# A change to a kernel

A Trainium2 kernel in raw Bass. Each change is traced through the code before it is run; then its result is given, and at the end why.

## The inputs

From the reference program:

~~~python
D_MODEL = 1024
BATCH = 1
SEQ = 256
DEPTH = 2
HEAD_DIM = 64
N_TOK_HEADS = 12
N_KV_HEADS = 3
GQA_GROUP = N_TOK_HEADS // N_KV_HEADS
N_MEM_HEADS = 4
N_MEM = 256
Q_W = N_TOK_HEADS * HEAD_DIM
KV_W = N_KV_HEADS * HEAD_DIM
QM_W = N_MEM_HEADS * HEAD_DIM
IN_W = Q_W + 2 * KV_W + QM_W
MIX_WIDTH = Q_W + QM_W
D_FF = -(-8 * D_MODEL // (3 * 256)) * 256
N_MIXERS = 3
BLOCK = 128
A_RADIUS = 128
C_GROUPS = ((128, 1), (512, 4), (2048, 16))
ROPE_THETA = 500000.0
ROPE_DIMS = HEAD_DIM // 4
AXIAL_THETA = 10000.0
GRID_W = 64
EPS = 1e-6
N_A = (DEPTH + 2) // N_MIXERS
N_B = (DEPTH + 1) // N_MIXERS
ATTN_SCALE = HEAD_DIM ** -0.5
Q_BLOCK = 128
D_FF_2 = 2816
NEG_BIG = -1e30
FORCE_SCORE = 1e9
A_HEADS = 6
A_Q_RANK = 192
A_KV_RANK = 128
A_NOPE = 64
A_ROPE = 32
A_V = 64
B_HEADS = 6
B_KV_GROUPS = 2
B_HPG = B_HEADS // B_KV_GROUPS
B_DH = 64
B_ROT = B_DH // 4
CMP_LEN = 32
CMP_STRIDE = 16
SLC_LEN = 64
SLC_TOPN = 16
WINDOW = 512
C_HEADS = 4
C_DH = 32
C_ROT = C_DH // 4
def setup_inputs(seed=0):
    out = dict(first_inputs(seed))
    for name, value in second_inputs(seed + 1).items():
        if name != "x":
            out[name + "_2"] = value
    return out
def setup_inputs(seed=0):
    import zlib
    import numpy as np
    out = dict(_drawn_inputs(seed))
    spreads = {}
    factors = {'mem_norm_g': 4.317,
     'attn_sink': 8.0,
     'qk_norm_g': 8.0,
     'g_ffn_pre': 2.711,
     'g_ffn_post': 3.699,
     'ffn1_norm_2': 8.0,
     'mix_norm_2': 7.398,
     'mla_q_norm_2': 8.0,
     'mla_kv_norm_2': 8.0,
     'nsa_pe_k_2': 8.0,
     'nsa_pe_v_2': 6.298,
     'nsa_phi_k1_2': 4.716,
     'nsa_phi_k2_2': 4.316,
     'diff_lq1_2': 8.0,
     'diff_lk1_2': 8.0,
     'diff_lq2_2': 8.0,
     'diff_lk2_2': 8.0,
     'diff_sub_norm_2': 55.524,
     'ffn2_norm_2': 8.0,
     'final_norm_2': 8.262}
    for name, (base, spread) in spreads.items():
        noise = np.random.default_rng([zlib.crc32(name.encode()), seed]).standard_normal(out[name].shape)
        drawn = base * np.exp(spread * noise) if base else spread * noise
        out[name] = jnp.asarray(drawn.astype(out[name].dtype))
    for name, factor in factors.items():
        out[name] = (out[name] * factor).astype(out[name].dtype)
    return out
~~~

## The kernel

This version passes the check below. Parts that the changes do not touch are left out, as marked.

~~~python
from contextlib import ExitStack
import concourse.bass as bass
from concourse import mybir
import numpy as np
F32 = mybir.dt.float32
F32R = mybir.dt.float32r
BF16 = mybir.dt.bfloat16
I32 = mybir.dt.int32
ALU = mybir.AluOpType
ACT = mybir.ActivationFunctionType
AX = mybir.AxisListType
P = 128
# ... lines 13 to 42 left out
FULL, CAUSAL, BAND = "full", "causal", "band"
# ... lines 44 to 74 left out
        self.name, self.sem, self.noted, self.n = name, sem, noted, 0
# ... lines 76 to 79 left out
    def at(self, key):
        return self.noted.get((self.name, key), 1)
class Unit:
    def __init__(self, q, k, first, end, value):
        self.q, self.k, self.first, self.end, self.value = q, k, first, end, value
# ... lines 85 to 176 left out
def build(nc, a, noted):
    with ExitStack() as ctx:
# ... lines 179 to 254 left out
        bank = [pair[i // 2][:, 512 * (i % 2):512 * (i % 2 + 1)] for i in range(4)] + [
            ctx.enter_context(nc.psum_tensor(f"bank{i}", [P, 512], F32)) for i in range(4, 8)]
# ... lines 257 to 274 left out
        def columns(w, first):
            return w[:, bass.ds(first, 256)].rearrange("(c p) n -> p c n", p=P)
        def rows(w, first):
            return w[bass.ds(first, 256), :].rearrange("(m p) n -> p m n", p=P)
        def plan_projection(w, parts):
            for first, _ in parts:
                units.append(columns(w, first))
# ... lines 282 to 291 left out
        for l in range(2):
            plan_projection(a["w_mem_kv"][l], ((0, 256), (256, 256)))
            for first, n in GROUPS1:
                for r in range(2):
                    units.append(a["w_in"][l][512 * r:512 * (r + 1), first:first + n]
# ... lines 297 to 340 left out
        rows_ready, turned, turned_hi, turned_lo = (
            sig(n) for n in ("rows_ready", "turned", "turned_hi", "turned_lo"))
# ... lines 343 to 363 left out
        def slot(i, first, last, lo=0, hi=SEQ):
            src, at = slot_home(i)
            return src[first:last, (i - at) * SEQ + lo:(i - at) * SEQ + hi]
# ... lines 367 to 374 left out
        def window_slots(w):
            src, first = slot_home(w.slot)
            at = (w.slot - first) * SEQ
# ... lines 378 to 450 left out
        def _(pool):
# ... lines 452 to 535 left out
            for l in range(2):
                norm(9 + 3 * l)
                if l:
                    pool.wait_ge(turned_lo.sem, turned_lo.at(("o2", 0, 7)))
# ... lines 540 to 587 left out
        def _(act):
# ... lines 589 to 608 left out
            def turn_hi(name, j, to=xt, used=None):
                for p in range(4):
# ... lines 611 to 613 left out
                    for e in range(2):
                        c = 2 * p + e
                        act.activation(hi_half(to, c), TURN[p][:, SEQ * e:SEQ * (e + 1)], ACT.Copy,
                                       scale=gain_t(j, c))\
                           .then_inc(turned_hi.sem, turned_hi.mark((name, p)))
            def projection(u0, parts, col0, k0, j, after=None, home=None):
                n = norm_column(j)
                factor = [rstd[:, n + t:n + t + 1] for t in range(NT)]
                for k, (first, new) in enumerate(parts):
# ... lines 623 to 628 left out
                    col = col0 + first + 256 - new
# ... lines 630 to 635 left out
            def first_group(u0, l, g, between=()):
                n = norm_column(1 + 4 * l)
                first, width = GROUPS1[g]
# ... lines 639 to 649 left out
                for t in range(NT):
                    act.activation(proj[:, t, first:first + width], group_bank(g, t)[:, 0:width], ACT.Copy,
# ... lines 652 to 672 left out
            def ffn(f):
# ... lines 674 to 678 left out
                def group(g, p, first=False):
                    if not first:
# ... lines 681 to 713 left out
            def attend(part, l, hooks={}, last_group=None):
# ... lines 715 to 735 left out
                for n in range(N + 3):
# ... lines 737 to 767 left out
                    if n >= 3 and part.pairs[n - 3].closes:
# ... lines 769 to 773 left out
                        else:
                            act.activation(hi_half(xt, c), O_B[:, 0:SEQ], ACT.Copy)\
                               .then_inc(turned_hi.sem, turned_hi.mark((OUT[second], l, c)))
# ... lines 777 to 839 left out
            for l in range(2):
# ... lines 841 to 882 left out
                    copy_windows(SECOND, l, f"latent k {k}")
                def last_queries():
                    copy_windows(SECOND, l, "q 2")
                def diff_windows():
                    latent_keys()
                    copy_windows(SECOND, l, "diff q")
                    copy_windows(SECOND, l, "diff k")
                def hidden_exp():
                    act.wait_ge(prep_ready.sem, prep_ready.at(("cmp", l)))
                    act.activation(hid_e[:, :], hid_e[:, :], ACT.Exp)\
                       .then_inc(small_act.sem, small_act.mark(("cmp", l)))
                def back_out(c):
                    act.wait_ge(small_mm.sem, small_mm.at(("back", l, c)))
                    src = QT_B[:, 0:SEQ]
                    act.activation(junk[:, 512:768], src, ACT.Square)\
                       .then_inc(task_out_a.sem, task_out_a.mark())
                    act.activation(diff_r[:, :], src, ACT.Copy)\
                       .then_inc(task_out_a.sem, task_out_a.mark((l, "back", c)))
                def forth_out(c):
                    act.wait_ge(small_mm.sem, small_mm.at(("forth", l, c)))
                    act.activation(hi_half(xt, c), QT_B[:, 0:SEQ], ACT.Copy)\
                       .then_inc(turned_hi.sem, turned_hi.mark(("o2", l, c)))
                def compressed_exp():
                    act.wait_ge(prep_ready.sem, prep_ready.at(("s_cmp", l)))
                    act.activation(s_cmp[:, 0:180], s_cmp[:, 0:180], ACT.Exp)\
                       .then_inc(small_act.sem, small_act.mark(("s_cmp", l)))
                if l == 0:
                    act.wait_ge(pool_order.sem, pool_order.at("zero2"))
                projection(u, UNITS2, 0, 1, 10 + 3 * l,
                           {1: latent_squares, 2: lambdas, 4: latent_queries, 5: diff_windows,
                            6: lambda: latent_windows(0), 7: last_queries, 8: gates})
                u += 9
                attend(SECOND, l, {(2, "between"): [lambda: copy_windows(SECOND, l, "latent q 4")],
                                   (4, "mid"): [hidden_exp], (5, "mid"): [lambda: back_out(6)],
                                   (8, "mid"): [lambda: forth_out(6), compressed_exp],
                                   (11, "last"): [lambda: back_out(7)], (13, "mid"): [lambda: forth_out(7)]})
                out_projection(u)
                u += 4
                turn_hi(("ffn2", l), 11 + 3 * l, used=u)
                squares_of(x, 11 + 3 * l)
                ffn(3 + 2 * l)
                u += 3 * NG
            c = norm_column(15)
            def final_squares(t, b):
                act.wait_ge(prep_ready.sem, prep_ready.at(("rows", "final", t, b)))
                act.wait_ge(squares.sem, squares.n)
                act.activation(junk[:, 0:512], x[:, t, 512 * b:512 * (b + 1)], ACT.Square,
                               accum_out=sumsq[:, 16 + 2 * t + b:17 + 2 * t + b])\
                   .then_inc(squares.sem, squares.mark(("final", t, b)))
            def final_scale(t):
                act.wait_ge(rows_ready.sem, rows_ready.at(("gained", t, 0)))
                act.wait_ge(rstd_ready.sem, rstd_ready.at(("norm", 15, t)))
                act.activation(final_rows(t, 0), final_rows(t, 0), ACT.Copy, scale=rstd[:, c + t:c + t + 1])\
                   .then_inc(final_a.sem, final_a.mark((t, 0)))
            final_squares(0, 0)
            final_squares(0, 1)
            final_squares(1, 0)
            final_scale(0)
            final_squares(1, 1)
            final_scale(1)
            act.wait_ge(final_a.sem, final_a.at((1, 0)))
            act.dma_start(final_out(1, 0), final_rows(1, 0)).then_inc(out_stored, 16)
        @block.vector
        def _(dve):
            def link(ins, signal=dve_order, key=None):
                ins.then_inc(signal.sem, signal.mark(key))
                dve.wait_ge(signal.sem, signal.n)
            def split_lo(u, i=0):
                s = u % RING
                dve.wait_ge(hi_ready, u + 1 + 6 * i)
                dve.tensor_tensor(w_lo[s][:, 0:filled(u)], raw[s][:, 0:filled(u)],
                                  w_hi[s][:, 0:filled(u)].bitcast(F32), ALU.subtract)\
                   .then_inc(lo_ready, 1)
            def lo_piece(u, i):
                s, cols = u % RING, slice(512 * i, 512 * (i + 1))
                if i == 0:
                    dve.wait_ge(hi_ready, u + 1)
                ins = dve.tensor_tensor(w_lo[s][:, cols], raw[s][:, cols], w_hi[s][:, cols].bitcast(F32),
                                        ALU.subtract)
                if i == 3:
# ... lines 963 to 971 stand in the diff
                           .then_inc(turned_lo.sem, turned_lo.mark((name, p)))
            def projection(u0, n, prepare=None):
                for k in range(n):
                    if prepare and k:
                        dve.wait_ge(proj_out.sem, proj_out.at(("unit", u0 + k - 1)))
                        prepare(k - 1)
                    if u0 + k + AHEAD < TOTAL:
                        split_lo(u0 + k + AHEAD)
                if prepare:
                    dve.wait_ge(proj_out.sem, proj_out.at(("unit", u0 + n - 1)))
                    prepare(n - 1)
            def sum_squares(parts, j, t):
                n = norm_column(j)
                link(dve.tensor_reduce(sumsq[:, n + t:n + t + 1],
                                       sumsq[:, 16 + parts * t:16 + parts * (t + 1)], AX.X, ALU.add),
                     head_squares, ("norm", j, t))
            def add_norm(j, following, t):
                dve.wait_ge(rstd_ready.sem, rstd_ready.at(("norm", j, t)))
                n = norm_column(j)
                for p in range(4):
                    xs = x[:, t, 256 * p:256 * (p + 1)]
                    dve.scalar_tensor_tensor(xs, osm[:, t, 256 * p:256 * (p + 1)],
                                             rstd[:, n + t:n + t + 1], xs, ALU.mult, ALU.add)\
                       .then_inc(prep_ready.sem, prep_ready.mark(("rows", following, p, t)))
            def ffn(f):
                u0, _, _, _, last = ffns[f]
                base = NG * f
                def add_cross(g, p):
                    dve.wait_ge(gate_cross, base + g + 1)
                    dve.tensor_tensor(by_m(gate_sum[p]), main_half(G_B), by_m(gate_sum[p]), ALU.add)\
                       .then_inc(gate_summed, 1)
                def gates(g, p, first=False):
                    if not first:
                        add_cross(g, p)
                    dve.wait_ge(gate_summed, base + g + 1)
                    dve.tensor_tensor(by_m(hid[p]), by_m(gate_sum[p]),
                                      rstd_rows.unsqueeze(1).to_broadcast([P, 2, SEQ]), ALU.mult)\
                       .then_inc(gates_ready, 1)
                def group(g, p):
                    dve.wait_ge(up_cross, base + g + 1)
                    dve.tensor_tensor(by_m(up_sum[p]), main_half(U_B), by_m(up_sum[p]), ALU.add)\
                       .then_inc(up_summed, 1)
                    dve.wait_ge(silu_ready, base + g + 1)
                    dve.wait_ge(up_summed, base + g + 1)
                    dve.tensor_tensor(hid[p][:, :], act_g[p][:, :], up_sum[p][:, :], ALU.mult)\
                       .then_inc(hidden_ready, 1)
                    dve.wait_ge(hidden_hi, base + g + 1)
                    dve.tensor_tensor(hid_lo[p][:, :], hid[p][:, :], hid_hi[p][:, :].bitcast(F32),
                                      ALU.subtract).then_inc(hidden_lo, 1)
                n = norm_column(norm_of(f))
                dve.wait_ge(rstd_ready.sem, rstd_ready.at(("norm", norm_of(f))))
                for t in range(NT):
                    link(dve.tensor_scalar(rstd_diag[:, P * t:P * (t + 1)], ident, rstd[:, n + t:n + t + 1],
                                           None, ALU.mult), prep_ready, ("diagonal", f))
                link(dve.tensor_scalar(half_rstd[:, :], rstd[:, n:n + 2], 0.5, None, ALU.mult))
                split_lo(u0 + 2)
                add_cross(0, 0)
                split_lo(u0 + 3)
                dve.wait_ge(small_mm.sem, small_mm.at(("rstd rows", f)))
                link(dve.tensor_copy(rstd_rows, ACC[0][:, 0:SEQ]), prep_ready, ("rstd rows", f))
                gates(0, 0, True)
                group(0, 0)
                split_lo(u0 + 4)
                gates(1, 1)
                split_lo(u0 + 5)
                group(1, 1)
                split_lo(u0 + 6)
                with dve.Fori(0, 4) as i:
                    for j in range(2):
                        split_lo(u0 + 7 + 3 * j, i)
                        gates(2 * i + j + 2, j)
                        split_lo(u0 + 8 + 3 * j, i)
                        group(2 * i + j + 2, j)
                        split_lo(u0 + 9 + 3 * j, i)
                split_lo(u0 + 31)
                gates(10, 0)
                split_lo(u0 + 32)
                group(10, 0)
                if not last:
                    split_lo(u0 + 33)
# ... lines 1052 to 1147 left out
            def chunk_lo(key, c, src):
                dve.wait_ge(turned_hi.sem, turned_hi.at(key))
                dve.tensor_tensor(lo_half(xt, c), src[:, 0:SEQ], hi_half(xt, c).bitcast(F32), ALU.subtract)\
                   .then_inc(turned_lo.sem, turned_lo.mark(key))
# ... lines 1152 to 1204 left out
            for l in range(2):
# ... lines 1206 to 1228 left out
                def norm_heads(name, first=0, last=7):
# ... lines 1230 to 1247 left out
                    for i in range(first, last):
# ... lines 1249 to 1342 left out
            for l in range(2):
# ... lines 1344 to 1441 left out
                def compressed_out():
                    dve.wait_ge(small_mm.sem, small_mm.at(("cmp2", l)))
                    k3 = k_cmp[:, :].rearrange("p (i u n) -> p i u n", u=2, n=N_CMP)
                    for u, g, first, count in ((0, 0, 0, 2), (0, 1, 2, 1), (1, 0, 0, 1), (1, 1, 1, 2)):
                        rows_ = slice(HD * u, HD * (u + 1))
                        dve.tensor_copy(k3[rows_, first:first + count, u, :],
# ... lines 1448 to 1546 left out
        def _(pe):
# ... lines 1548 to 1550 left out
            def turn_piece(name, p, src=x, landed=None):
# ... lines 1552 to 1555 left out
                if name == ("mix", 0):
                    pe.wait_ge(turned_lo.sem, turned_lo.at(("mem", p)))
# ... lines 1558 to 1574 left out
                            last = pe.transpose(TURN[p][:, SEQ * e + P * t:SEQ * e + P * (t + 1)],
                                                x[:, t, P * c:P * (c + 1)], ident)
                        if t:
                            last.then_inc(turned.sem, turned.mark((name, p)))
            def turn(name, src=x, landed=None):
                for p in range(4):
                    turn_piece(name, p, src, landed)
            def three(out, hi, lo, w_h, w_l, first, last):
                pe.matmul(out, hi, w_h, start=first, stop=False)
                pe.matmul(out, lo, w_h, start=False, stop=False)
                return pe.matmul(out, hi, w_l, start=False, stop=last)
            def first_unit(out):
                for t in range(NT):
                    o = out[:, 256 * t:256 * (t + 1)]
                    if t == 0:
                        pe.wait_ge(hi_ready, 1)
                    for c in range(KC):
                        if t == 0 and c % 2 == 0:
                            pe.wait_ge(turned_hi.sem, turned_hi.at(("mem", c // 2)))
                        pe.matmul(o, xt_chunk(t, hi_half(memt, c)), w_hi[0][:, 256 * c:256 * (c + 1)],
                                  start=(c == 0), stop=False)
                    for c in range(KC):
                        if t == 0 and c % 2 == 0:
                            pe.wait_ge(turned_lo.sem, turned_lo.at(("mem", c // 2)))
                        pe.matmul(o, xt_chunk(t, lo_half(memt, c)), w_hi[0][:, 256 * c:256 * (c + 1)],
                                  start=False, stop=False)
                    if t == 0:
                        pe.wait_ge(lo_ready, 1)
                    for c in range(KC):
                        last = pe.matmul(o, xt_chunk(t, hi_half(memt, c)), w_lo[0][:, 256 * c:256 * (c + 1)],
                                         start=False, stop=(c == KC - 1))
                last.then_inc(unit_used, 1)
            def projection(u0, n, k0, src=xt, seq=0, pieces=None, before=None, banks=None):
                order = range(KC)
                for k in range(n):
                    s = (u0 + k) % RING
                    if before and k in before:
                        before[k]()
                    if u0 + k == 0:
                        first_unit(ACC[k0 % 4])
                        continue
                    pe.wait_ge(lo_ready, u0 + k + 1)
                    if seq + k >= 4:
                        pe.wait_ge(proj_out.sem, proj_out.at(("unit", u0 + k - 4)))
                    for t in range(NT):
                        for c in order:
                            if pieces and k == 0 and t == 0 and c % 2 == 0:
                                pe.wait_ge(turned_lo.sem, turned_lo.at((pieces, c // 2)))
                            out = (banks or ACC)[(k0 + k) % 4]
                            last = three(out[:, 256 * t:256 * (t + 1)],
                                         xt_chunk(t, hi_half(src, c)), xt_chunk(t, lo_half(src, c)),
                                         w_hi[s][:, 256 * c:256 * (c + 1)], w_lo[s][:, 256 * c:256 * (c + 1)],
                                         c == order[0], c == order[-1])
                    last.then_inc(unit_used, 1)
            def first_projection(u0, pieces, units_, windows):
                for k in units_:
                    s, g, r = (u0 + k) % RING, k // 2, k % 2
                    n = GROUPS1[g][1]
                    if k in windows:
                        windows[k]()
                    pe.wait_ge(lo_ready, u0 + k + 1)
                    if g and r == 0:
                        pe.wait_ge(proj_out.sem, proj_out.at(("unit", u0 + 1 if g == 2 else u0 - 1)))
                    for c in range(4):
                        if g == 0 and c % 2 == 0:
                            pe.wait_ge(turned_lo.sem, turned_lo.at((pieces, 2 * r + c // 2)))
                        for i, (x_part, w_part) in enumerate(((hi_half, w_hi), (lo_half, w_hi), (hi_half, w_lo))):
                            for t in range(NT):
                                last = pe.matmul(group_bank(g, t)[:, 0:n],
                                                 xt_chunk(t, x_part(xt, 4 * r + c)),
                                                 w_part[s][:, n * c:n * (c + 1)],
                                                 start=(r == 0 and c == 0 and i == 0),
                                                 stop=(r == 1 and c == 3 and i == 2))
                    last.then_inc(unit_used, 1)
            def ffn(f, pieces):
                u0 = ffns[f][0]
                base = NG * f
                def wide(u, i, out, first=False):
                    s = u % RING
                    pe.wait_ge(hi_ready, u + 1 + 6 * i)
# ... lines 1655 to 1662 stand in the diff
                    for c in range(KC):
                        for m in range(2):
                            last = pe.matmul(out[:, 512 * m + SEQ:512 * (m + 1)], w[1][:, c, P * m:P * (m + 1)],
                                             hi_half(xt, c), start=False, stop=(c == KC - 1))
                    return last
                def gate_up(u, i, g):
                    pe.wait_ge(gate_summed, base + g)
                    wide(u, i, G_B).then_inc(unit_used, 1)
                    pe.wait_ge(up_summed, base + g)
                    wide(u + 1, i, U_B).then_inc(unit_used, 1)
                def down(u, i, g, p, first, last_group):
                    s = u % RING
                    pe.wait_ge(lo_ready, u + 1 + 6 * i)
                    pe.wait_ge(hidden_lo, base + g + 1)
                    for i1 in range(2):
                        for i2 in range(NT):
                            t, b = (i1, i2) if last_group and f in (0, 1, 5) else (i2, i1)
                            for m in range(2):
                                lo = SEQ * m + P * t
                                last = three(ACC[2 * t + b][:, :], hid_hi[p][:, lo:lo + P],
                                             hid_lo[p][:, lo:lo + P],
                                             w_hi[s][:, D * m + 512 * b:D * m + 512 * (b + 1)],
                                             w_lo[s][:, D * m + 512 * b:D * m + 512 * (b + 1)],
                                             first and m == 0, last_group and m == 1)
                            if last_group and f == 5 and i1 + i2 < 2:
                                last.then_inc(quarter_used, 1)
                        if last_group and f < 5 and i1 == 0:
                            last.then_inc(half_used, 1)
                    last.then_inc(unit_used, 1)
                wide(u0, 0, G_B, True).then_inc(unit_used, 1)
                wide(u0 + 1, 0, U_B).then_inc(unit_used, 1)
                pe.wait_ge(prep_ready.sem, prep_ready.at(("diagonal", f)))
                pe.matmul(ACC[0][:, 0:SEQ], ones[:, :], rstd_diag, start=True, stop=True)\
                  .then_inc(small_mm.sem, small_mm.mark(("rstd rows", f)))
                gate_up(u0 + 2, 0, 1)
                pe.wait_ge(prep_ready.sem, prep_ready.at(("rstd rows", f)))
                down(u0 + 4, 0, 0, 0, True, False)
                with pe.Fori(0, 4) as i:
                    for j in range(2):
                        gate_up(u0 + 5 + 3 * j, i, 2 * i + j + 2)
                        down(u0 + 7 + 3 * j, i, 2 * i + j + 1, 1 - j, False, False)
                gate_up(u0 + 29, 0, 10)
                down(u0 + 31, 0, 9, 1, False, False)
                down(u0 + 32, 0, 10, 0, False, True)
            def bank_free(part, l, task):
                prev = part.before(task)
                if prev is None:
                    return
                if prev[0] == "windows":
                    sgn = heads_out[part.windows[prev[1]].by]
                    pe.wait_ge(sgn.sem, sgn.at((l, part is SECOND, prev[1])))
                elif prev[0] == "back":
                    pe.wait_ge(task_out_a.sem, task_out_a.at((l, *prev)))
                elif prev[0] == "forth":
                    pe.wait_ge(turned_lo.sem, turned_lo.at(("o2", l, prev[1])))
                else:
                    pe.wait_ge(task_out_v.sem, task_out_v.at((l, *prev)))
            def turn_windows(part, l, name, ready=()):
                w = part.windows[name]
                if name not in part.early and name not in part.opening:
                    bank_free(part, l, ("windows", name))
                elif name in part.early and part.early.index(name) >= 4:
                    prev = part.early[part.early.index(name) - 4]
                    sgn = heads_out[part.windows[prev].by]
                    pe.wait_ge(sgn.sem, sgn.at((l, part is SECOND, prev)))
                for sgn, key in ready:
                    pe.wait_ge(sgn.sem, sgn.at(key))
                for m, (src, col) in enumerate(w.sources):
                    for t in range(NT):
                        out = window_bank(part, name)[:, SEQ * m + P * t:SEQ * m + P * (t + 1)]
                        last = pe.transpose(out[0:w.rows, :], token_rows(src, t, col, w.rows), ident)
                last.then_inc(heads_turned.sem, heads_turned.mark((l, part is SECOND, name)))
            def out_half(l, second, u0, k, t):
                s = (u0 + k) % RING
                r, b = OUT_ROWS[second][k // 2], k % 2
                order = [c for c in (ORDER1, ORDER2)[second] if c // 4 == r]
                if t == 0:
                    pe.wait_ge(lo_ready, u0 + k + 1)
                for c in order:
                    if k % 2 == 0 and t == 0:
                        pe.wait_ge(turned_lo.sem, turned_lo.at((OUT[second], l, c)))
# ... lines 1744 to 1751 left out
            def attend(part, l, task_of, ready, last_unit, last_group=None):
                second = part is SECOND
                N = len(part.pairs)
                def scores(n):
# ... lines 1756 to 1768 left out
                    if masks:
                        for t in range(NT):
                            lo, width = scores_at(pr.kind, t)
                            first = 0 if pr.kind == BAND and t else 3 * P - width
                            for u in range(2):
                                pe.matmul(out[:, 512 * u + lo:512 * u + lo + width], ident_b[:, :],
                                          masks_b[:, first:first + width], start=(t == 0), stop=False)
                    for t in range(NT):
                        lo, width = scores_at(pr.kind, t)
                        for u, unit in enumerate(pr.units):
                            last = pe.matmul(out[:, 512 * u + lo:512 * u + lo + width],
                                             slot(unit.q, unit.first, unit.end, P * t, P * (t + 1)),
                                             slot(unit.k, unit.first, unit.end, 0, width),
# ... lines 1782 to 1799 left out
                def values(n):
# ... lines 1801 to 1803 left out
                    if k and (pr.opens or pr.factor and pr.factor[0] == "gate" and pr.factor[2] == 1):
# ... lines 1805 to 1807 left out
                        else:
                            pe.wait_ge(turned_lo.sem, turned_lo.at((OUT[second], l, c)))
# ... lines 1810 to 1819 left out
                    for t in range(NT):
                        first = P * t if pr.kind == CAUSAL else 0
                        for u, unit in enumerate(pr.units):
                            src, col = unit.value
                            last = pe.matmul(o[u][:, first:SEQ], token_rows(src, t, col, HD),
                                             probs_t[n % 2][:, 512 * u + SEQ * t:512 * u + SEQ * (t + 1) - first],
# ... lines 1826 to 1873 left out
            for l in range(2):
                if l == 0:
                    projection(u, 2, 0, memt, pieces="mem",
# ... lines 1877 to 1906 left out
            for l in range(2):
# ... lines 1908 to 2004 left out
                projection(u, 9, 1, pieces=("mix2", l),
# ... lines 2006 to 2045 left out
~~~

## The check

Each version is built for the chip and then run in the instruction-level simulator with its race detector on. The run must end, and the outputs must be finite and agree with the reference within bounds. A version can fail by a data race, a semaphore race, a deadlock, NaN or inf, wrong values, a read of memory that it has not written, or a refusal by the build. The simulator fills memory that was never written with NaN and refuses most reads of bytes that still belong to an earlier tile. The race detector takes semaphore waits and drains, with what follows from them, as order. Queue order serves between TensorE's matmuls and transposes, except in the row-tile case below; on another engine it does not order a compute instruction's write after an earlier compute instruction's read, whatever the distance. It also counts as data races, when nothing orders them, two engines on one PSUM bank and 32-partition quadrant, reads included; two matmuls from different row tiles of one tiling mode into one bank and quadrant; and two Pool instructions in which different Q7 cores both read or both write the same 16 partitions, the cores being counted from each operand's start partition. A wait on an engine's compute instruction covers its earlier compute instructions. Most reads of SBUF or PSUM bytes last written under another tensor's name are refused, padding included.

## Change 1, to the kernel above

~~~diff
--- before.py
+++ after.py
@@ -963,9 +963,9 @@
                     ins.then_inc(lo_ready, 1)
             def turn_lo(name, j, to=xt):
                 for p in range(4):
-                    dve.wait_ge(turned_hi.sem, turned_hi.at((name, p)))
                     for e in range(2):
                         c = 2 * p + e
+                        dve.wait_ge(turned_hi.sem, turned_hi.at((name, p)) - 1 + e)
                         dve.scalar_tensor_tensor(lo_half(to, c), TURN[p][:, SEQ * e:SEQ * (e + 1)],
                                                  gain_t(j, c), hi_half(to, c).bitcast(F32), ALU.mult,
                                                  ALU.subtract)\
@@ -1655,8 +1655,8 @@
                     w = [v[s][:, :].rearrange("p (c n) -> p c n", c=KC) for v in (w_hi, w_lo)]
                     for j in range(2 * KC):
                         m, c = (j // KC, j % KC) if first else (j % 2, j // 2)
-                        if first and m == 0 and c % 2 == 0:
-                            pe.wait_ge(turned_lo.sem, turned_lo.at((pieces, c // 2)))
+                        if first and m == 0:
+                            pe.wait_ge(turned_lo.sem, turned_lo.at((pieces, c // 2)) - 1 + c % 2)
                         pe.matmul(out[:, 512 * m:512 * (m + 1)], w[0][:, c, P * m:P * (m + 1)],
                                   xt[:, 2 * SEQ * c:2 * SEQ * (c + 1)], start=(c == 0), stop=False)
                     pe.wait_ge(lo_ready, u + 1 + 6 * i)
~~~

### Trace

1. Hunk one, `turn_lo` on the vector queue: the single wait per `p` on `turned_hi` at `(name, p)` becomes one wait per `e`, at that value minus 1 for `e = 0` and the full value for `e = 1`. It touches `TURN[p]` (PSUM), `hi_half`/`lo_half` of `to`, `turned_hi` and `turned_lo`.
Hunk two, `wide` on the tensor queue: with `first` and `m == 0`, the wait on `turned_lo` is made for every `c`, at `at((pieces, c // 2)) - 1 + c % 2`, where it was made for even `c` at the full value. It touches `xt`, `out` (`G_B`) and `turned_lo`.

2. What does the value minus 1 stand for in hunk one? The scalar queue runs `for e in range(2)` with `act.activation(hi_half(to, c), TURN[p][:, SEQ * e:SEQ * (e + 1)], ACT.Copy, ...)` and `.then_inc(turned_hi.sem, turned_hi.mark((name, p)))`. Each `p` gives two increments under one key. The body of `mark` is left out. The old code needed both halves behind one wait, so the key holds the later count. If the semaphore stands at S before the call, `p = 0` gives S+1 and S+2, `p = 1` gives S+3 and S+4, and `p = 3` gives S+7 and S+8. The new waits are S+1, S+2 for `p = 0`, S+3, S+4 for `p = 1`, and S+7, S+8 for `p = 3`.

3. Does the e = 0 operation then read finished data? It reads `hi_half(to, 2p)`, written by the activation whose increment gives S+2p+1, and `TURN[p][:, 0:256]`, whose transposes that activation had already needed. For `p = 0` the wait at S+1 covers chunk 0. For `p = 3` the wait at S+7 covers chunk 6. The values are right, and chunk 2p+1 is touched only after the full count.

4. Does the e = 0 operation meet another engine in the same bank? It reads `TURN[p][:, 0:256]` in fp32, bytes 0 to 1023 of the tensor's row. The activation for `e = 1` reads `TURN[p][:, 256:512]`, bytes 1024 to 2047. The definition of `TURN` is left out, but the printed `bank` list is made of 512-column fp32 pieces, which are 2048 bytes, one whole bank, and `TURN[p]` is indexed over exactly 512 columns. The PSUM page of the Trainium skill gives a bank as 2 KiB per partition and says that accesses by two different engines to one bank and quadrant at once collide, two reads at disjoint columns included. Both operands span all partitions, so all four quadrants are shared.

5. Is there an order between those two reads? Before the change, the vector queue waited for S+2, so both scalar reads of the bank were complete. Now it waits for S+1, which the e = 0 activation posts. The e = 1 activation follows on the scalar queue with no wait between, and nothing printed makes it wait for the vector read of half 0. In the other direction, the vector instruction for `e = 0` starts without S+2. Neither precedes the other. For `p = 0` the pair is the activation on `TURN[0][:, 256:512]` and `scalar_tensor_tensor` on `TURN[0][:, 0:256]`; the same pair arises for `p = 1`, `2` and `3`, and for each call of `turn_lo`. The detector counts this as a data race, reads included.

6. Does hunk two read a lo half too early? `turn_lo` increments `turned_lo` once per `e` under `(name, p)`. Take T before the call: c = 0 waits for T+1, c = 1 for T+2, c = 2 for T+3, c = 7 for T+8. The moving operand `xt[:, 2 * SEQ * c:2 * SEQ * (c + 1)]` is chunk c's hi and lo. The vector operation that posts T+c+1 writes that lo half after waiting for that hi half, so both have landed. With `first`, `m` is 0 for j = 0 to 7 and 1 for j = 8 to 15, by which time T+8 has been met. This closes for the SBUF operands.

7. Could the earlier start of `G_B` meet readers of a `TURN` bank? The first matmul may now run while half 1 of `TURN[0]` is being read. The layouts of `G_B` and `TURN` are left out, so this stays open and no finding rests on it.

8. Can the new waits hang or be met by wrong increments? Each target is no higher than the old one, and the increments come from one queue each in order, so no wait becomes unreachable.

9. Weighing: the dependences on values traced in steps 3 and 6 hold, and the counts are reachable. The fault met first is the shared bank of `TURN[p]`, read by the scalar engine for `e = 1` and by the vector engine for `e = 0` with no order, already at the first `turn_lo` call. The forecast is a data race of the PSUM bank kind.

Verdict before the run: it fails with a data race (chance of passing: 4 in 100).

### Result

The version failed with a data race.

~~~text
PsumBankConflict: PSUM bank conflict (core 0): DVE READ(pair0) and the earlier Activation READ(pair0) both use PSUM bank 0, partitions 0-31, and nothing orders them: the earlier instruction is Activation instruction #10 and engine DVE is only synchronized with Activation instructions through #9.
Prior Instruction I-971 : ACT Activation out=[dt.float32r@memt_108_set+512:[[4096, 128], [1, 256]]] in=[dt.float32@pair0_set+256:[[1024, 128], [1, 256]], 0, dt.float32@gains_t_71_set+1:[[88, 128], [1, 1]], 0] func=ActivationFunctionType.Copy  update:S[turned_hi]++1
Current Instruction I-2948 : DVE TensorScalarPtr wait:S[turned_hi]>=1 out=[dt.float32r@memt_108_set+256:[[4096, 128], [1, 256]]] in=[dt.float32@pair0_set:[[1024, 128], [1, 256]], dt.float32@gains_t_71_set:[[88, 128], [1, 1]], dt.float32@memt_108_set:[[4096, 128], [1, 256]]] op0=AluOpType.mult reverse0=False op1=AluOpType.subtract reverse1=False apply_transpose=False is_tensor_scalar_addr=False is_scalar_tensor_tensor=True is_tensor_tensor_scan=False negate_second_output=False  update:S[turned_lo]++1
~~~

## Trying a fix

Steps 4 and 5: DVE I-2948 reads pair0 columns 0-255 after #9, while Activation #10, I-971, reads columns 256-511. The full count must precede both DVE reads. Likely G_B's first half shares TURN[0]'s bank, so the c = 0 matmul needs both DVE reads finished too.

~~~diff
--- before.py
+++ after.py
@@ -964,7 +964,7 @@
             def turn_lo(name, j, to=xt):
                 for p in range(4):
+                    dve.wait_ge(turned_hi.sem, turned_hi.at((name, p)))
                     for e in range(2):
                         c = 2 * p + e
-                        dve.wait_ge(turned_hi.sem, turned_hi.at((name, p)) - 1 + e)
                         dve.scalar_tensor_tensor(lo_half(to, c), TURN[p][:, SEQ * e:SEQ * (e + 1)],
                                                  gain_t(j, c), hi_half(to, c).bitcast(F32), ALU.mult,
@@ -1657,5 +1657,5 @@
                         m, c = (j // KC, j % KC) if first else (j % 2, j // 2)
                         if first and m == 0:
-                            pe.wait_ge(turned_lo.sem, turned_lo.at((pieces, c // 2)) - 1 + c % 2)
+                            pe.wait_ge(turned_lo.sem, turned_lo.at((pieces, c // 2)) - int(c > 0 and c % 2 == 0))
                         pe.matmul(out[:, 512 * m:512 * (m + 1)], w[0][:, c, P * m:P * (m + 1)],
                                   xt[:, 2 * SEQ * c:2 * SEQ * (c + 1)], start=(c == 0), stop=False)
~~~

Waiting for both activations closes every ACT-DVE overlap in TURN[p]. The tensor queue waits for T+2 at c = 0, protecting a likely alias of G_B and TURN[0], but keeps T+3, T+5 and T+7 at c = 2, 4 and 6. Those counts cover their hi and lo halves. The remaining risk is a left-out bank layout in which G_B's first half shares a later TURN bank, but the old waits would already have raced there. Chance of passing: 90 in 100.

The patched version passed the check.

The run confirms that the patched version passes the check; it was not run on a chip. The patch cures the fault and gives up the first hunk's overlap, while the tensor queue keeps T+3, T+5 and T+7. "The full count must precede both DVE reads" is too strong: the e = 1 activation could wait for the first vector read instead. That `G_B` shares `TURN[0]`'s bank is a guess at left-out lines; no run tested the `c = 0` wait alone.

## Why change 1 failed

The rule is stated by the message and the check, and the Trainium skill's PSUM page gives it too: two engines must not be in one bank and quadrant at once, reads at disjoint columns included. Before the change, the one wait before the `e` loop protected these reads.

A chip would be exposed to harm as well: that page measured overlapping ScalarE and VectorE reads raising the collision error and mostly returning wrong data. This kernel on a chip was not run.

The trace in hindsight. Steps 4 and 5 decided it, and the message bears them out. Step 2 inferred from the old wait that a key holds the later count, because `mark` is left out; the printed wait of 1, ordered through #9, agrees. Step 4 inferred the layout of `TURN`; the message settles `pair0`, bank 0, for the first call. Step 7, on `G_B` against `TURN`, stays open: the failing run ended at this conflict, the patched version waits for the full count at `c = 0`, and the layout of `G_B` is not printed.

To carry over. When a wait between two engines on PSUM is split into finer counts, check which bank and quadrant are used by the producing engine's instructions that the smaller count no longer covers, besides whether the data for the first part is ready. Such an access is safe where another wait orders it.
